# A change to a kernel

A Trainium2 kernel in raw Bass. Each change is traced through the code before it is run; then its result is given, and at the end why.

## The inputs

From the reference program:

~~~python
D_MODEL = 1024
BATCH = 1
SEQ = 1024
DEPTH = 1
N_META = 16
CHUNK = 128
Q_BLOCK = 128
PAD = CHUNK - N_META
D_SSD = 2 * D_MODEL
SSD_HEAD_DIM = 64
H_SSD = D_SSD // SSD_HEAD_DIM
SSD_GROUPS = 4
D_STATE = 128
CONV_K = 4
CONV_DIM = D_SSD + 2 * SSD_GROUPS * D_STATE
H_ATT = 16
ATT_HEAD_DIM = 64
D_ATT = H_ATT * ATT_HEAD_DIM
N_COLS = D_SSD + CONV_DIM + H_SSD + D_ATT + 3 * D_ATT + H_ATT + 2 * D_MODEL
EPS = 1e-6
PLE_DIM = 256
HEAD_DIM = 64
DIFF_HEADS = 4
DIFF_QK = 2 * HEAD_DIM
DIFF_V = 2 * HEAD_DIM
DIFF_WIDTH = DIFF_HEADS * DIFF_V
DIL_HEADS = 8
DIL_WIDTH = DIL_HEADS * HEAD_DIM
DIL_PATTERNS = ((128, 1), (512, 4), (2048, 16))
MIX_WIDTH = DIFF_WIDTH + DIL_WIDTH
NORM_EPS = 1e-6
MASK_VALUE = -1e30
IN_SPLIT_SIZES = (
    DIFF_HEADS * DIFF_QK,
    DIFF_HEADS * DIFF_QK,
    DIFF_WIDTH,
    DIL_WIDTH,
    DIL_WIDTH,
    DIL_WIDTH,
    MIX_WIDTH,
)
IN_WIDTH = sum(IN_SPLIT_SIZES)
_drawn_inputs = setup_inputs
def setup_inputs(seed=0):
    out = dict(first_inputs(seed))
    for name, value in second_inputs(seed + 1).items():
        if name != "x":
            out[name + "_2"] = value
    return out
def setup_inputs(seed=0):
    import zlib
    import numpy as np
    out = dict(_drawn_inputs(seed))
    spreads = {}
    factors = {'mix_norm_g_2': 6.635,
     'diff_q_norm_g_2': 8.0,
     'diff_k_norm_g_2': 8.0,
     'lambda_q1_2': 6.07,
     'lambda_k1_2': 4.399,
     'lambda_k2_2': 3.909,
     'diff_sub_norm_g_2': 8.0,
     'dil_q_norm_g_2': 8.0,
     'dil_k_norm_g_2': 8.0,
     'ple_norm_g_2': 8.0}
    for name, (base, spread) in spreads.items():
        noise = np.random.default_rng([zlib.crc32(name.encode()), seed]).standard_normal(out[name].shape)
        drawn = base * np.exp(spread * noise) if base else spread * noise
        out[name] = __import__('jax').numpy.asarray(drawn.astype(out[name].dtype))
    for name, factor in factors.items():
        out[name] = (out[name] * factor).astype(out[name].dtype)
    return out
~~~

## The kernel

This version passes the check below. Parts that the changes do not touch are left out, as marked.

~~~python
import concourse.bass as bass
from concourse import mybir
from contextlib import ExitStack
import math
F32 = mybir.dt.float32
F32R = mybir.dt.float32r
BF16 = mybir.dt.bfloat16
ALU = mybir.AluOpType
ACT = mybir.ActivationFunctionType
P = 128
D = 1024
T = 1024
META = 16
L = META + T
KT = D // P
CH = T // P
# ... lines 17 to 61 left out
        last = gemm_k(nc, out, w_hi, w_lo, a_hi(k), a_lo(k), k, kk)
# ... lines 63 to 66 left out
class Weights:
    def __init__(self, nc, ctx, src):
        self.nc, self.src, self.base = nc, src, -2
        self.raw = ctx.enter_context(nc.sbuf_tensor("w_raw", [P, 2, KT, P], F32))
        self.hi = ctx.enter_context(nc.sbuf_tensor("w_hi", [P, 2, KT, P], F32R))
        self.lo = ctx.enter_context(nc.sbuf_tensor("w_lo", [P, 2, KT, P], F32R))
# ... lines 73 to 87 left out
    def split(self, eng, i, per, n):
        m = i * per + (self.base + n + 2)
        r = n % 2
        eng.wait_ge(self.loaded[r], i * (8 * per) + 8 * (self.base + n - r + 2) + 16)
        eng.wait_ge(self.used, m + 1)
        eng.sem_inc(self.turns, 1)
        self.nc.gpsimd.tensor_scalar(self.hi[:, r], self.raw[:, r], 1.0, 1.0, ALU.mult, ALU.mult).then_inc(self.hi_done, 1)
        eng.wait_ge(self.hi_done, m + 1)
        self.nc.gpsimd.tensor_tensor(self.lo[:, r], self.raw[:, r], self.hi[:, r].bitcast(F32),
                                     ALU.subtract).then_inc(self.ready, 1)
        eng.wait_ge(self.ready, m + 1)
        eng.sem_inc(self.raw_free, 1)
    def wait(self, eng, i, per, n):
        eng.wait_ge(self.ready, i * per + (self.base + n + 1))
def least(eng, sem, n):
    if not isinstance(n, int) or n > 0:
        eng.wait_ge(sem, n)
# ... lines 105 to 117 left out
        ps = K.psum
# ... lines 119 to 221 left out
def ssd_phase(nc, K, u_hi, u_lo, sm):
    NCH, NP = CH + 1, 6 * 3
    with ExitStack() as ctx:
        sb = lambda n, sh, dt=F32: ctx.enter_context(nc.sbuf_tensor(n, sh, dt))
        W = K.W
# ... lines 227 to 244 left out
        y_ok, st_ok = s("y"), s("states")
# ... lines 246 to 271 left out
        ps = K.psum
# ... lines 273 to 327 left out
        def _(pe):
# ... lines 329 to 373 left out
            def one(g, more):
# ... lines 375 to 424 left out
                def outputs(c):
# ... lines 426 to 430 left out
                    for f in range(4):
                        at = lambda j: ps[64 * j:64 * j + 64, 512 * y_bank(c) + P * f:512 * y_bank(c) + P * (f + 1)]
# ... lines 433 to 477 left out
        def _(act):
# ... lines 479 to 492 left out
            def one(g, more):
# ... lines 494 to 571 left out
                def early_gate(i):
                    for h in range(2):
# ... lines 574 to 576 left out
                        nc.scalar.activation(z[:, i, 512 * h:512 * h + 512], bank(2 * i + h), ACT.Copy).then_inc(fill_ok, 1)
# ... lines 578 to 594 left out
            for j, (a, b) in enumerate(THIRDS):
                act.wait_ge(rows_mm, j + 1)
                nc.scalar.activation(rows[:, a:b], ps[0:SM, 512 * (3 + j):512 * (3 + j) + b - a], ACT.Copy).then_inc(rows_ok, 1)
            groups(act, one)
        @block.vector
        def _(dve):
# ... lines 601 to 646 left out
            def forget_rows():
# ... lines 648 to 655 left out
                stt(el[F].bitcast(F32R), ncT[F], -0.125, eh[F], ALU.mult, ALU.subtract).then_inc(el_ok, 1)
            nc.vector.memset(sgn[:, 0:SSD_H], 1.0)
            sc.link(nc.vector.memset(sgn[:, SSD_H:SM], -1.0))
            for g in range(GROUPS):
# ... lines 660 to 675 left out
                def make_xdt(c):
# ... lines 677 to 680 left out
                    if c >= 3:
                        dve.wait_ge(y_ok, g * 8 + c - 2)
# ... lines 683 to 690 left out
                def clamp(d):
                    dve.wait_ge(sums_in[d % 2], g * 64 + 16 * ((d + 1) // 2))
                    if d >= 4:
                        dve.wait_ge(y_ok, g * 8 + d - 3)
# ... lines 695 to 706 left out
                def carry(c):
# ... lines 708 to 712 left out
                    if c >= 2:
                        dve.wait_ge(y_ok, g * 8 + c - 1)
# ... lines 715 to 721 left out
                def skip(c):
                    a, b = chunk_cols(c)
                    dve.wait_ge(y_ok, g * 8 + c)
# ... lines 725 to 770 left out
def ssd_out_phase(nc, K, u_hi, u_lo, res, late):
    NY = 16
    with ExitStack() as ctx:
        sb = lambda n, sh, dt=F32: ctx.enter_context(nc.sbuf_tensor(n, sh, dt))
        W = K.W
# ... lines 776 to 783 left out
        ps = K.psum
# ... lines 785 to 816 left out
        def _(act):
# ... lines 818 to 822 left out
            def split(h, k):
                act.wait_ge(y_in[k // 4], 16 * h + 16)
                nc.scalar.activation(y_hi[:, k], yraw[:, k], ACT.Copy).then_inc(hi_ok, 1)
# ... lines 826 to 828 left out
            def finish(h, f):
# ... lines 830 to 832 left out
                nc.scalar.activation(res[:, f % 2], ps[:, 512 * (f % 4):512 * (f % 4 + 1)], ACT.Copy).then_inc(copied, 1)
                act.wait_ge(copied, h * 8 + f + 5)
                act.dma_start(out[h, f], res[:, f % 2]).then_inc(stored[f % 2], 16)
            def late_gate(i):
                for j in range(2):
# ... lines 838 to 841 left out
                    nc.scalar.activation(late[:, i, 512 * j:512 * j + 512], gate_bank(i, j), ACT.Copy).then_inc(gate_ok, 1)
# ... lines 843 to 868 left out
        def _(dve):
            for k in range(2 * NY):
                dve.wait_ge(hi_ok, k + 1)
                nc.vector.tensor_tensor(y_lo[:, k % NY], yraw[:, k % NY], y_hi[:, k % NY].bitcast(F32), ALU.subtract).then_inc(lo_ok, 1)
# ... lines 873 to 880 left out
def fox_phase(nc, K, u_hi, u_lo, fm):
# ... lines 882 to 912 left out
    with ExitStack() as ctx:
        sb = lambda n, sh, dt=F32: ctx.enter_context(nc.sbuf_tensor(n, sh, dt))
        W = K.W
# ... lines 916 to 930 left out
        st_ok, exp_ok, pv_ok, o_ok = s("scores"), s("exp"), s("values"), s("o_copied")
        acc_ok, sum_ok = s("accumulated"), s("summed")
        d_ok = s("sums_copied")
        z_ok, den_ok, num_ok, y_ok = s("z"), s("den"), s("num"), s("y")
# ... lines 935 to 937 left out
        ps = K.psum
        ST, MX, OB, FB = 0, 1024, 2048, 3072
# ... lines 940 to 989 left out
        def _(pe):
# ... lines 991 to 1046 left out
            def maxima(g, r, x):
# ... lines 1048 to 1055 left out
                for i, a, e, o in pieces[x]:
                    d0, d1 = max(a, META + P * i), min(e, META + P * (i + 1))
                    at = lambda j, c: MX + 512 * j + o + c - a
# ... lines 1059 to 1073 left out
            def values(p, x, more):
                h, kb = units[x]
                n, q0 = rows(h, kb), first(h, kb) - 512 * h
                if kb == 0:
                    pe.wait_ge(o_ok, p * 2 + h + 1)
# ... lines 1079 to 1143 left out
        def _(act):
            def empty(p, r, u, more=True):
# ... lines 1146 to 1160 left out
                if u in (Z0, Z1):
                    act.wait_ge(y_ok, p * 2 + u - Z0 + 1)
                dst = {0: q_hi[:, 1 - r, a - META:b - META], 1: k_hi[:, 1 - r, a:b], 2: zT[:, a - META:b - META], 3: vT[:, a:b]}[tile[u]]
                nc.scalar.activation(dst, bank(b - a), ACT.Copy).then_inc(proj_act, 1)
# ... lines 1165 to 1173 left out
            def query_rows(g, h):
                act.wait_ge(max_mm, g * NM + TURN[h] + 1)
                nc.scalar.activation(eq[:, 512 * h:512 * h + 512], ps[:, MX:MX + 512], ACT.Copy, scale=-8.0).then_inc(rows_ok, 1)
            def copy_out(p, h):
                act.wait_ge(pv_ok, p * NU + (5 if h == 0 else 14) + NU)
                act.wait_ge(y_ok, p * 2 + h + 2)
                nc.scalar.activation(num[:, :], ps[:, OB:OB + 512], ACT.Copy).then_inc(o_ok, 1)
            def copy_sums(p, h):
                act.wait_ge(sum_ok, p * 2 + h + 3)
                act.wait_ge(y_ok, p * 2 + h + 2)
                nc.scalar.activation(den[:, :], ps[:, OB + 512:OB + 1024], ACT.Copy).then_inc(d_ok, 1)
            def store(p, h):
                act.wait_ge(y_ok, p * 2 + h + 3)
# ... lines 1187 to 1225 left out
            act.sem_inc(o_ok, 1)
# ... lines 1227 to 1242 left out
        def _(dve):
            def low(p, r, u):
# ... lines 1245 to 1248 left out
                nc.vector.tensor_tensor(lo[:, 1 - r, c], u_bank(p, r, u, True, b - a), hi[:, 1 - r, c].bitcast(F32), ALU.subtract).then_inc(proj_low, 1)
# ... lines 1250 to 1273 left out
            def invert(p, h):
                dve.wait_ge(o_ok, p * 2 + h + 2)
                dve.wait_ge(d_ok, p * 2 + h + 3)
                nc.vector.reciprocal(den[:, :], den[:, :]).then_inc(den_ok, 1)
            def finish(p, h):
# ... lines 1279 to 1283 left out
                nc.vector.tensor_tensor(yt[:, h], num[:, :], zT[:, 512 * h:512 * h + 512], ALU.mult).then_inc(y_ok, 1)
# ... lines 1285 to 1310 left out
            dve.sem_inc(y_ok, 2)
# ... lines 1312 to 1332 left out
def merge_phase(nc, K, u_hi, u_lo, fm, h_hi, h_lo):
    with ExitStack() as ctx:
        sb = lambda n, sh, dt=F32: ctx.enter_context(nc.sbuf_tensor(n, sh, dt))
        W = K.W
# ... lines 1337 to 1342 left out
        y_in, hi_ok, lo_ok, p_in = [s(f"yin{k}") for k in range(4)], s("hi"), s("lo"), [s("pin0"), s("pin1")]
# ... lines 1344 to 1354 left out
        ps = K.psum
        def store(act, f):
            act.wait_ge(m_ok, f + 1)
            act.dma_start(K.s["merged"][f], pssd[:, f % 2]).then_inc(stored[f % 2], 16)
            if f + 2 < KT:
                act.wait_ge(stored[f % 2], 16 * (f // 2 + 1))
                act.dma_start(pssd[:, f % 2], K.s["pssd"][f + 2]).then_inc(p_in[f % 2], 16)
# ... lines 1362 to 1408 left out
        def _(act):
            def high(k):
                nc.scalar.activation(h_hi[:, k, 0:512], head(k), ACT.Copy).then_inc(mh_ok, 1)
            act.sem_inc(sig_ok, 4)
            nc.scalar.activation(den, ps[:, 2560:3072], ACT.Copy).then_inc(taken, 1)
            nc.scalar.activation(num, ps[:, 2048:2560], ACT.Copy).then_inc(taken, 1)
            for k in range(4):
                act.dma_start(raw[:, k], K.s["yatt"][k]).then_inc(y_in[k], 16)
            for k in range(2):
                act.dma_start(pssd[:, k], K.s["pssd"][k]).then_inc(p_in[k], 16)
            for k in range(KT):
# ... lines 1420 to 1422 left out
                nc.scalar.activation(y_hi[:, k], raw[:, k % 4], ACT.Copy).then_inc(hi_ok, 1)
# ... lines 1424 to 1464 left out
        def _(dve):
# ... lines 1466 to 1470 left out
            for k in range(KT):
# ... lines 1472 to 1476 left out
                nc.vector.tensor_tensor(y_lo[:, k], raw[:, k % 4], y_hi[:, k].bitcast(F32), ALU.subtract).then_inc(lo_ok, 1)
            def low(k):
                dve.wait_ge(mh_ok, k + 1)
                nc.vector.tensor_tensor(h_lo[:, k, 0:512], head(k), h_hi[:, k, 0:512].bitcast(F32), ALU.subtract).then_inc(ml_ok, 1)
            for f in range(KT):
                dve.wait_ge(p_in[f % 2], 16 * (f // 2 + 1))
# ... lines 1483 to 1502 left out
def post_phase(nc, K, a_hi, a_lo, o1, x1, row_of):
# ... lines 1504 to 1509 left out
    with ExitStack() as ctx:
        sb = lambda n, sh, dt=F32: ctx.enter_context(nc.sbuf_tensor("o_" + n, sh, dt))
        W = K.W
# ... lines 1513 to 1525 left out
        ps = K.psum
# ... lines 1527 to 1592 left out
        def _(act):
            def high(k):
                act.wait_ge(m_in[k], 16)
                nc.scalar.activation(a_hi[:, k, SECOND], raw[:, k], ACT.Copy).then_inc(hi_ok, 1)
            def root(n, src):
                nc.scalar.activation(rs[:, :], src, ACT.Sqrt, scale=1.0 / D, bias=K.eps[:, 0:1]).then_inc(rooted, 1)
            act.wait_ge(unit, 2)
            act.sem_inc(W.used, 1)
            for u in range(UNITS):
# ... lines 1602 to 1617 left out
                for k in highs_in.get(u, []):
                    act.wait_ge(un_ok, k + 1)
                    nc.scalar.activation(a_hi[:, k, FIRST], un[:, k % 2], ACT.Copy).then_inc(h_hi, 1)
# ... lines 1621 to 1629 left out
        def _(dve):
            tt = nc.vector.tensor_tensor
            def low(k):
                dve.wait_ge(hi_ok, k + 1)
                tt(a_lo[:, k, SECOND], raw[:, k], a_hi[:, k, SECOND].bitcast(F32), ALU.subtract).then_inc(lo_ok, 1)
            def invert(n):
                dve.wait_ge(rooted, n + 1)
                nc.vector.reciprocal(rs[:, :], rs[:, :]).then_inc(inverted, 1)
                dve.wait_ge(inverted, n + 1)
            def split(k):
                dve.wait_ge(h_hi, k + 1)
                tt(a_lo[:, k, FIRST], un[:, k % 2], a_hi[:, k, FIRST].bitcast(F32), ALU.subtract).then_inc(h_lo, 1)
# ... lines 1642 to 1675 left out
            split(KT - 1)
def mixers_phase(nc, K, u_hi, u_lo, strips, pt, S, V_p, acc0, o1, x1, row_of):
    PASSES, DIFF, U, SPAN = 8, 4, 16, 2 * T - P
    diff = lambda p: p < DIFF
    base = lambda p: U * min(p, DIFF) + U // 2 * max(p - DIFF, 0)
    UNITS = base(PASSES)
    pass_of = lambda X: (X // U, X % U) if X < base(DIFF) else (DIFF + (X - base(DIFF)) // 8, X % 8)
    AQ = T // 4
# ... lines 1684 to 1701 left out
    def smalls(p, x):
# ... lines 1703 to 1708 left out
            out.append(("N", p - 1, 1))
        if x == 9 and p >= 0 and diff(p):
# ... lines 1711 to 1717 stand in the diff
        if q < PASSES:
            if x in sums_of(q):
# ... lines 1720 to 1728 left out
    for p in range(-1, PASSES):
        for x in range(U):
            for it in smalls(p, x):
                number[it] = len(number)
    number[("D", PASSES - 1, 1)] = len(number)
    roots = {it: n for n, it in enumerate(it for it in number if it[0] in "SN")}
    is_late = lambda p, x, it: it[0] == "E" and x == 6 or it[0] in ("D", "P", "EB", "EP") or it[0] == "T" and (p < 0 or x == 13)
    def scored(p, x):
        if p >= DIFF:
            return base(p) + x // 2 if x % 2 == 0 else None
        X = U * p + x + 1
        return X if 0 <= X < base(DIFF) else None
    def valued(p, x):
        if 0 <= p < DIFF:
            return U * p + x
        if p >= DIFF and (x == U - 1 or x % 2 == 0 and x > 0):
            return base(p) + (7 if x == U - 1 else x // 2 - 1)
        return None
    def pieces(p, x):
# ... lines 1748 to 1753 left out
        at = pass_pieces if diff(p + 1) else {8: [0], 9: [1], 10: [2, 3], 11: [4, 5], 12: [6], 13: [7]}
        return [(p + 1, a) for a in at.get(x, [])]
    with ExitStack() as ctx:
        sb = lambda n, sh, dt=F32: ctx.enter_context(nc.sbuf_tensor("a_" + n, sh, dt))
        W = K.W
# ... lines 1759 to 1771 left out
        gfull, gfree, sfull, sfree = s("proj_full"), s("proj_free"), s("small_full"), s("small_free")
# ... lines 1773 to 1776 left out
        acc_ok, o_ok, den_ok, den_c, inv_ok, num_ok, y_ok, z_ok = (s(n) for n in ["sums_gathered", "o_copied", "den", "den_chain", "inverted", "num", "y", "z"])
# ... lines 1778 to 1783 left out
        ps = K.psum
        ST, MX, OB, GB = 0, 1024, 2048, 3072
        gbank = lambda n: ps[:, GB + 512 * (n % 2):GB + 512 * (n % 2) + 512]
# ... lines 1787 to 1791 left out
        def place_of(p, x, it):
            if it[0] in ("EB", "EP"):
# ... lines 1794 to 1802 stand in the diff
        pws = [t[:, :, :].rearrange("p h c -> p (h c)") for t in (un, sq)]
        p_chunks = strips[:, 0, 0:2 * P * (CH - 1)].rearrange("p (c n) -> p c n", n=2 * P)
        p_in = lambda c: p_chunks[:, c] if c < CH - 1 else strips[:, 1, 1536:1536 + 2 * P]
        p_hi, p_lo = (lambda k, h, o=o: u_hi[:, o + 2 * k + h, 512:T] for o in (0, 4))
# ... lines 1807 to 1809 left out
        mixed = lambda k: vT[:, k % 2] if k < LAST else zT[:, 2 * LAST % 4]
        ple = lambda f: (sq, un)[f % 2]
        p_got, w_got, pturn, p_hi_ok, p_lo_ok, w_hi_ok, w_lo_ok, ple_mm, ple_ok = (s(n) for n in
            ["p_in", "pw_in", "p_turned", "p_hi", "p_lo", "pw_hi", "pw_lo", "ple_mm", "ple_copied"])
# ... lines 1814 to 1820 stand in the diff
        strip_at = lambda i, c: T - P - P * i + c
        key_bank = lambda q, a: ST if q == 0 and a < 11 and a % 2 == 1 else MX
# ... lines 1823 to 1840 left out
        def least(eng, sem, n):
            if n > 0:
                eng.wait_ge(sem, n)
        @block.sync
        def _(sp):
# ... lines 1846 to 1854 left out
            def store(p, h):
                n = 2 * p + h
                sp.wait_ge(y_ok, n + 1 if diff(p) else 2 * p + 2)
# ... lines 1858 to 1871 left out
            for p in range(PASSES):
                q = p + 1
                if p == LAST:
                    sp.wait_ge(lo_ok, 4 * PASSES)
# ... lines 1876 to 1879 left out
                    sp.dma_start(p_in(CH - 1), tokens[:, CH - 1]).then_inc(p_got, 16)
                    sp.wait_ge(add_ok, base(LAST))
# ... lines 1882 to 1888 left out
                if p == LAST:
                    for k in range(LAST):
                        if k < 2:
                            sp.wait_ge(sfree, number[("P", LAST, 1)] + 1)
# ... lines 1893 to 1907 left out
            for i in range(4):
                sp.wait_ge(stored[i], 16 * len(range(i, 2 * PASSES, 4)))
        @block.gpsimd
        def _(pool):
            def split_rows(q, g):
# ... lines 1913 to 1917 left out
                at, new = slice(512 * (g % 2), 512 * (g % 2) + 512), un[:, c % 2]
                hi, lo = (t[:, at] if diff(q) else classes(t)[:, :, P * (g % 2):P * (g % 2) + P] for t in (hi, lo))
# ... lines 1920 to 1924 left out
                if g in (GQ0, GQ1) and q >= DIFF:
                    if q > DIFF:
                        pool.wait_ge(st_ok, base(q - 1) + 4)
                    nc.gpsimd.tensor_copy(tok[:, 0, at], un[:, c % 2]).then_inc(tok_ok, 1)
                pool.wait_ge(hi_ok, c + 1)
                nc.gpsimd.tensor_tensor(lo, new, hi.bitcast(F32), ALU.subtract).then_inc(lo_ok, 1)
# ... lines 1931 to 1936 left out
            for p in range(-1, PASSES):
                q = p + 1
                for x in range(U):
                    if q < PASSES and x in normed_at(q):
                        split_rows(q, normed_at(q)[x])
                    if q < PASSES and not diff(q) and x in (13, 14):
                        key_tokens(q, x - 13)
# ... lines 1944 to 1950 stand in the diff
            pool.wait_ge(w_got, 32)
            pool.wait_ge(gfull, 8 * PASSES)
            for i in range(2):
                raw, b = pws[i].rearrange("p (b c) -> p b c", b=2), slice(2 * i, 2 * i + 2)
# ... lines 1955 to 1961 stand in the diff
                n = 8 * q + place(q, g)
                a = 512 * (g % 2)
                if k == 0:
                    least(pe, gfree, n - 1)
# ... lines 1966 to 1973 left out
            def extra(it):
                kind, q, g = it
# ... lines 1976 to 1982 stand in the diff
                if kind == "S":
                    pe.wait_ge(sq_ok, number_of(q, g) + 1)
                    last = nc.tensor.matmul(bank, K.pairs[:, :], sq[:, number_of(q, g) % 2], start=True, stop=True)
                if kind == "N":
                    pe.wait_ge(o_ok, 2 * q + g + 1)
                    last = nc.tensor.matmul(bank, K.ones[:, :], den[:, :], start=True, stop=True)
                if kind == "T":
                    pe.wait_ge(gfree, 8 * q + place(q, GV0 + g) + 1)
                    if q > DIFF and g == 0:
                        pe.wait_ge(o_ok, 2 * q - 1)
                    for m in range(4):
                        last = nc.tensor.transpose(bank[:, P * m:P * m + P], vT[:, g, P * m:P * m + P], K.ident[:, :])
                if kind == "P":
                    for c in range(4):
                        last = nc.tensor.transpose(bank[:, P * c:P * c + P], turned(vT[:, g])[:, c], K.ident[:, :])
                if kind == "E":
                    pe.wait_ge(mn_ok, 4 * q + 2 * g + 2)
                    for m in range(4):
                        b = 4 * g + m
                        last = nc.tensor.transpose(bank[:, P * m:P * m + P], mn[:, 2 * b:2 * b + P], K.ident[:, :])
                if kind == "EB":
                    pe.wait_ge(ttr_ok, base(q) + 8)
                if kind in ("EB", "EP"):
                    for b in range(8):
                        n = 2 * b + (16 if kind == "EP" else 0)
                        to = ps[:, MX + P * b:MX + P * b + P]
                        last = nc.tensor.transpose(to, mn[:, n:n + P], K.ident[:, :])
                last.then_inc(sfull, 1)
            def keys(q, a):
# ... lines 2012 to 2016 left out
                if not diff(q):
# ... lines 2018 to 2021 left out
                    for s, b in enumerate(LISTS[a][1:]):
                        for j in range(2):
                            r, at = slice(64 * j, 64 * j + 64), MX + 512 * j + AQ * s
# ... lines 2025 to 2028 left out
                qs, ks = slice(P * i, P * i + P), slice(512 * f, 512 * f + 512)
# ... lines 2030 to 2035 left out
            def scores(X):
# ... lines 2037 to 2062 left out
                ks, qs = slice(P * kb, P * kb + P), slice(512 * h, 512 * h + 512)
                for t, (ka, qa) in enumerate([(k_hi, q_hi), (k_hi, q_lo), (k_lo, q_hi)]):
                    for j in range(2):
                        r = slice(64 * j, 64 * j + 64)
                        nc.tensor.matmul(out(j), ka[r, p % 2, ks], qa[r, p % 2, qs], start=(t == 0), stop=False)
# ... lines 2068 to 2071 left out
            def values(X):
# ... lines 2073 to 2081 left out
                if kb == 0:
                    least(pe, o_ok, 2 * p + h - 1)
                pe.wait_ge(w_ok, X + 1)
                nc.tensor.matmul(ps[:, OB + 512 * h:OB + 512 * h + 512], V[:, kb].rearrange("p t d -> p (t d)"),
                                 pt[:, X % 3, 0], start=(kb == 0), stop=(kb == 7)).then_inc(pv_ok, 1)
            def spread(X, p, u):
# ... lines 2088 to 2093 stand in the diff
                    pe.wait_ge(sfree, number[("P", p, 1)] + 1)
                pe.wait_ge(exp_ok, X + 1)
                for s, (kind, b) in enumerate(blocks(u)):
                    for h in range(2) if kind == "band" else [b // 4]:
                        for j in range(2):
                            out = ps[64 * j:64 * j + 64, OB + 512 * h:OB + 512 * h + 512].rearrange("p (c a) -> p c a", c=2)
# ... lines 2100 to 2104 left out
                                last = nc.tensor.matmul(out[:, b // 2 % 2], V_p[:, b // 2, b % 2, j], w,
                                                        start=False, stop=(b % 4 == 3), skip_group_check=True)
# ... lines 2107 to 2116 stand in the diff
                if n == 0:
                    pe.wait_ge(w_lo_ok, 2)
                    pe.wait_ge(p_lo_ok, 4)
                least(pe, ple_ok, n - 1)
                gemm(nc, gbank(n), of(pw_hi, f), of(pw_lo, f), lambda k: p_hi(k, h), lambda k: p_lo(k, h), kk=2).then_inc(ple_mm, 1)
            pe.sem_inc(gfull, 1)
            for p in range(-1, PASSES):
                q = p + 1
                for x in range(U):
                    X = scored(p, x)
                    gemms = share(q, x) if q < PASSES else []
# ... lines 2128 to 2146 left out
                    if len(gemms) < 3:
                        for it in late:
# ... lines 2149 to 2166 stand in the diff
                        pe.wait_ge(mix_lo, k + 1)
                    last = gemm_k(nc, ps[:, 512 * u:512 * u + 512], W.hi[:, u], W.lo[:, u], u_hi[:, k, 0:512], u_lo[:, k, 0:512], k)
                if u == 0 and LAST in ks:
                    last.then_inc(gfull, 1)
        @block.scalar
        def _(act):
            def empty(q, g):
# ... lines 2174 to 2177 left out
                if g <= GQ1:
# ... lines 2179 to 2182 left out
                    nc.scalar.activation(un[:, c % 2], gbank(n), ACT.Copy).then_inc(gfree, 1)
                elif g <= GV1:
# ... lines 2185 to 2190 left out
                    nc.scalar.activation(vT[:, g - GV0], gbank(n), ACT.Copy).then_inc(gfree, 1)
                else:
                    m = 2 * q + g - GZ0
                    least(act, stored[m % 4], 16 * (m // 4))
                    nc.scalar.activation(zT[:, m % 4], gbank(n), ACT.Copy).then_inc(gfree, 1)
            def serve(it):
                kind, q, g = it
                if kind == "EP":
                    return
                act.wait_ge(sfull, number[it] + 1)
                if kind == "S":
                    if number_of(q, g) >= 4 * q + 2:
                        act.wait_ge(un_ok, number_of(q, g) - 1)
                    if g == GK0 and q >= 2 and diff(q - 2):
                        act.wait_ge(den_c, 2 * q - 2)
                    halve(it, 64)
                if kind == "N":
                    if g == 0 and q + 1 < PASSES:
                        act.wait_ge(un_ok, 4 * q + 8)
                    halve(it, P)
                if kind == "D":
                    nc.scalar.activation(den[:, :], small(it), ACT.Copy).then_inc(sfree, 1)
                if kind == "T":
                    if q:
                        act.wait_ge(pv_ok, base(q - 1) + (12 + 4 * g if diff(q - 1) else 2 + 2 * g))
                    src = small(it).rearrange("p (c t d) -> p c t d", c=4, t=2)
                    nc.scalar.activation(V[:, 4 * g:4 * g + 4], src, ACT.Copy).then_inc(sfree, 1)
                if kind == "P":
                    act.wait_ge(pv_ok, base(q))
                    src = small(it).rearrange("p (c t d) -> p c t d", c=4, t=2)
                    nc.scalar.activation(V_p[:, :, g], src, ACT.Copy).then_inc(sfree, 1)
                if kind == "EB":
                    nc.scalar.activation(classes(junk), turned(ps[:, MX:MX + T]), ACT.Copy, scale=-8.0).then_inc(sfree, 1)
                if kind == "E":
                    least(act, st_ok, 16 * (q - 1) + 8 + 8 * g)
                    nc.scalar.activation(eq[:, g], small(it), ACT.Copy, scale=-8.0).then_inc(sfree, 1)
# ... lines 2227 to 2258 left out
            def copy_out(p, h):
                n = 2 * p + h
                act.wait_ge(pv_ok, base(p) + (8 + 8 * h if diff(p) else 6 + 2 * h))
                least(act, y_ok, n)
                o = ps[:, OB + 512 * h:OB + 512 * h + 512]
                if diff(p):
                    nc.scalar.activation(den[:, :], o, ACT.Square)
                nc.scalar.activation(num[:, :], o, ACT.Copy).then_inc(o_ok, 1)
            def gates(q):
                act.wait_ge(gfree, 8 * q + 8)
# ... lines 2269 to 2272 left out
            def root_x(n, bank):
                nc.scalar.activation(num[:, :], bank, ACT.Sqrt, scale=1.0 / D, bias=K.eps[:, 0:1]).then_inc(rootx, 1)
            def squares_x(ks):
                for k in ks:
# ... lines 2277 to 2279 left out
            def highs_x(ks):
                for k in ks:
                    act.wait_ge(unx_ok, k + 1)
                    nc.scalar.activation(u_hi[:, k, 512:T], unx(k), ACT.Copy).then_inc(hix_ok, 1)
# ... lines 2284 to 2293 left out
                if x == 4:
                    highs_x(range(3, KT))
# ... lines 2296 to 2302 stand in the diff
                else:
                    act.wait_ge(y_ok, 2 * PASSES)
                nc.scalar.activation(u_hi[:, k, 0:512], mixed(k), ACT.Copy).then_inc(mix_hi, 1)
            def take_ple(n):
                f, h = n // 2, n % 2
                act.wait_ge(ple_mm, n + 1)
                least(act, ple_st[f % 2], 16 * (f // 2))
                nc.scalar.activation(ple(f)[:, h], gbank(n), ACT.Copy).then_inc(ple_ok, 1)
                if h == 1:
                    act.wait_ge(ple_ok, n + 1)
                    act.dma_start(K.s["ple"][f], ple(f).rearrange("p h c -> p (h c)")).then_inc(ple_st[f % 2], 16)
            act.wait_ge(cleared, 1)
            for p in range(-1, PASSES):
                q = p + 1
                for x in range(U):
# ... lines 2318 to 2324 left out
                    if x == 13 and q < PASSES and diff(q):
                        logs(q, 0)
                    late = [it for it in smalls(p, x) if is_late(p, x, it)]
# ... lines 2328 to 2335 stand in the diff
                    if X is not None:
                        exps(X)
# ... lines 2338 to 2344 stand in the diff
                        if it[0] in "SN":
                            inverse_root(it)
                    for g, k in share(q, x) if q < PASSES else []:
# ... lines 2348 to 2351 left out
                            row_sums(n, a // 2)
                    if p >= 0 and x == (10 if diff(p) else 7):
# ... lines 2354 to 2362 stand in the diff
            act.wait_ge(gfull, 8 * PASSES + 1)
            act.sem_inc(W.used, 1)
        @block.vector
        def _(dve):
            tt, stt = nc.vector.tensor_tensor, nc.vector.scalar_tensor_tensor
# ... lines 2368 to 2374 stand in the diff
            def add(X):
                p, u = pass_of(X)
# ... lines 2377 to 2385 left out
                for s, (kind, b) in enumerate(blocks(u)):
                    at = slice(AQ * s, AQ * s + AQ)
                    last = tt(shaped(pt[:, X % 3, :, at], kind), shaped(bank[:, :, at], kind), bias_of(p, kind, b), ALU.add)
# ... lines 2389 to 2425 left out
            def reach(q, a):
# ... lines 2427 to 2432 left out
                for s, n in enumerate(LISTS[a][1:]):
                    kind, b = list_block(a, n)
                    row = 2 * n if kind == "band" else 16 + 2 * b
                    for j in range(2):
                        at = 512 * j + AQ * s
# ... lines 2438 to 2441 left out
            def merge_rows(q):
# ... lines 2443 to 2445 left out
                stt(eq[:, :, :].rearrange("p h c -> p (h c)"), ps[:, MX:MX + T], -8.0, junk, ALU.mult, ALU.min).then_inc(sfree, 1)
# ... lines 2447 to 2449 left out
            def lse_rows(q, h):
# ... lines 2451 to 2458 left out
                tt(rows, ln[:, q % 2, i], nm[:, q % 2, i], ALU.subtract).then_inc(lse_c, 1)
# ... lines 2460 to 2465 left out
                tt(lows(1)[:, i], rows, high.bitcast(F32), ALU.subtract).then_inc(mn_ok, 1)
                dve.wait_ge(mn_ok, 2 * n + 2)
            def accumulate(X):
# ... lines 2469 to 2472 left out
                if u == 0 and p > DIFF:
                    dve.wait_ge(sfull, number[("D", p - 1, 1)] + 1)
# ... lines 2475 to 2489 left out
            def invert(p, h, part):
                dve.wait_ge(sfree, number[("D", p, h)] + 1)
                c = slice(256 * part, 256 * part + 256)
                nc.vector.reciprocal(den[:, c], den[:, c]).then_inc(inv_ok, 1)
# ... lines 2494 to 2499 left out
            def finish(p, h):
                n = 2 * p + h
                m = n % 4
                if diff(p):
                    dve.wait_ge(den_c, n + 1)
                    stt(num[:, :], num[:, :], K.outgain[:, 0:1], den[:, :], ALU.mult, ALU.mult).then_inc(num_ok, 1)
                else:
                    dve.wait_ge(inv_ok, 2 * (n - 2 * DIFF) + 2)
                    tt(num[:, :], num[:, :], den[:, :], ALU.mult).then_inc(num_ok, 1)
                dve.wait_ge(num_ok, n + 1)
                if not diff(p):
                    dve.wait_ge(z_ok, 2 * p + 2)
                    o = num[:, :].rearrange("p (c a) -> p c a", c=2)
# ... lines 2513 to 2515 left out
                    last.then_inc(y_ok, 1)
                    return
                dve.wait_ge(z_ok, n + 1)
                tt(zT[:, m], num[:, :], zT[:, m], ALU.mult).then_inc(y_ok, 1)
# ... lines 2520 to 2532 left out
            def low_x(k):
                dve.wait_ge(hix_ok, k + 1)
                tt(u_lo[:, k, 512:T], unx(k), u_hi[:, k, 512:T].bitcast(F32), ALU.subtract).then_inc(lox_ok, 1)
# ... lines 2536 to 2547 left out
            for p in range(-1, PASSES):
                q = p + 1
                for x in range(U):
# ... lines 2551 to 2560 stand in the diff
                        lse_rows(q, 0)
                    if p >= 1 and x == 2 and diff(p - 1):
                        root_step(p - 1, 1)
                    if p >= 1 and x == 3:
# ... lines 2565 to 2571 stand in the diff
                    for n, a in pieces(p, x):
                        maxima(n, a)
                    if X is not None and X < base(DIFF):
                        weigh(X)
                    elif X is not None:
                        accumulate(X)
                    if x == 15 and q < PASSES and not diff(q):
# ... lines 2579 to 2586 stand in the diff
            low_mix(LAST)
def tail_phase(nc, K, xr, a_hi, a_lo):
# ... lines 2589 to 2591 left out
    with ExitStack() as ctx:
        sb = lambda n, sh, dt=F32: ctx.enter_context(nc.sbuf_tensor("t_" + n, sh, dt))
        W = K.W
# ... lines 2595 to 2609 left out
        ps = K.psum
# ... lines 2611 to 2617 left out
        def _(sp):
            def residual(ks):
                for k in ks:
# ... lines 2621 to 2686 left out
        def _(act):
            def high(k):
                act.wait_ge(mix_in[k], 16)
                nc.scalar.activation(a_hi[:, k, 512:T], raw[:, k], ACT.Copy).then_inc(hi_ok, 1)
            def root(h):
                act.wait_ge(summed, h + 1)
                least(act, scaled, KT * h)
                nc.scalar.activation(rs[:, :], bank(SUM + h), ACT.Sqrt, scale=1.0 / D, bias=K.eps[:, 0:1]).then_inc(rooted, 1)
            def normed_high(h, k):
                act.wait_ge(scaled, KT * h + k + 1)
                nc.scalar.activation(a_hi[:, k, 512 * h:512 * h + 512], un[:, k % 2], ACT.Copy).then_inc(r_hi, 1)
            def back(v):
                act.wait_ge(turned, v + 1)
                least(act, stored[v % 4], 16 * (v // 4))
                nc.scalar.activation(raw[:, v % 4], bank(TURN + v % 2), ACT.Copy).then_inc(copied, 1)
# ... lines 2702 to 2731 left out
        def _(dve):
            tt = nc.vector.tensor_tensor
            def low(k):
                dve.wait_ge(hi_ok, k + 1)
                tt(a_lo[:, k, 512:T], raw[:, k], a_hi[:, k, 512:T].bitcast(F32), ALU.subtract).then_inc(lo_ok, 1)
            def invert(h):
                dve.wait_ge(rooted, h + 1)
                nc.vector.reciprocal(rs[:, :], rs[:, :]).then_inc(inverted, 1)
                dve.wait_ge(inverted, h + 1)
            def normed(h, ks):
# ... lines 2742 to 2745 left out
                for k in ks:
                    dve.wait_ge(r_hi, KT * h + k + 1)
                    tt(a_lo[:, k, c], un[:, k % 2], a_hi[:, k, c].bitcast(F32), ALU.subtract).then_inc(r_lo, 1)
# ... lines 2749 to 2754 left out
            for u in range(UNITS):
# ... lines 2756 to 2763 left out
                at = xr[:, u % KT, half_of(u)]
                tt(at, at, unit_bank(u), ALU.add).then_inc(added, 1)
# ... lines 2766 to 2770 left out
            for v in range(UNITS):
# ... lines 2772 to 2778 left out
                at = xr[:, v % KT, half_of(v)]
                tt(at, at, gate[:, v % 2], ALU.add).then_inc(sum_ok, 1)
def program(nc, d, s):
    K = Kernel(d, s)
    with ExitStack() as top:
        sb = lambda n, sh, dt=F32: top.enter_context(nc.sbuf_tensor(n, sh, dt))
        K.psum = top.enter_context(nc.psum_tensor("psum", [P, 4096], F32))
        K.ident, K.ones = sb("ident", [P, P]), sb("ones", [P, P])
        K.eps = sb("eps", [P, 1])
        K.pairs = sb("pairs", [P, P])
        K.neglam, K.outgain = sb("neglam", [P, 1]), sb("outgain", [P, 1])
        K.gains = sb("gains", [P, 4 * KT])
        K.W = Weights(nc, top, K.d["w_all"])
# ... lines 2792 to 2794 left out
        K.kept = top.enter_context(nc.semaphore("xT_kept"))
        K.pssd_st = [top.enter_context(nc.semaphore(f"pssd_stored{r}")) for r in range(2)]
# ... lines 2797 to 2819 left out
        with ExitStack() as two:
            sb2 = lambda n, sh, dt=F32: two.enter_context(nc.sbuf_tensor(n, sh, dt))
            SPAN = 2 * T - P
# ... lines 2823 to 2854 left out
    I = {k: np.asarray(v) for k, v in inputs.items()}
# ... lines 2856 to 2933 left out
~~~

## The check

Each version is built for the chip and then run in the instruction-level simulator with its race detector on. The run must end, and the outputs must be finite and agree with the reference within bounds. A version can fail by a data race, a semaphore race, a deadlock, NaN or inf, wrong values, a read of memory that it has not written, or a refusal by the build. The simulator fills memory that was never written with NaN and refuses most reads of bytes that still belong to an earlier tile.

## Change 1, to the kernel above

~~~diff
--- before.py
+++ after.py
@@ -1711,7 +1711,7 @@
             out.append(("N", p, 0))
         if x == 0 and p >= 1 and not diff(p - 1):
             out.append(("D", p - 1, 1))
-        if x == 13 and p >= 0 and not diff(p):
+        if x == (11 if p == PASSES - 1 else 13) and p >= 0 and not diff(p):
             out.append(("D", p, 0))
         if x in (0, 2) and p >= 0 and not diff(p):
             out.append(("P", p, x // 2))
@@ -1794,9 +1794,9 @@
                 return MX
             if p < DIFF:
                 return OB + 512 * (x < 8)
-            return MX if x < 9 else OB
+            return MX if x < 9 or p == PASSES - 1 else OB
         placed = {it: place_of(p, x, it) for p in range(-1, PASSES) for x in range(U) for it in smalls(p, x)}
-        placed[("D", PASSES - 1, 1)] = OB + 512
+        placed[("D", PASSES - 1, 1)] = MX
         small = lambda it: ps[:, placed[it]:placed[it] + 512]
         ms = lambda it: vT[:, (number_of(it[1], it[2]) if it[0] == "S" else 1 - it[2]) % 2]
         halves = sb("minus_half_eps", [P, 1])
@@ -1814,7 +1814,8 @@
         ple_st = [s(f"ple_stored{i}") for i in range(2)]
         LAST = PASSES - 1
         MIX_AT = {5 + k: k for k in range(LAST)}
-        TURN_AT, PLE_AT = {0: 0, 2: 1}, {x: [0, 1] if x == 4 else [x - 3] for x in range(4, U)}
+        PLE_AT = {x: [x - 3] for x in range(3, U)}
+        turn_bank = lambda k, h: GB + 512 * h if k == 0 else (MX + 512, OB)[h]
         y2 = lambda it: sq[:, 1] if it[0] == "N" else vT[:, 0] if it[2] == GQ1 else den[:, :]
         sqx = lambda k: (acc0[:, 1], zT[:, 3], V[:, 4:8].rearrange("p c t d -> p (c t d)"))[k % 3]
         unx = lambda k: den[:, :] if k % 2 else zT[:, 2]
@@ -1944,7 +1945,7 @@
                     if p < 0:
                         if x in opening:
                             W.split(pool, 0, 0, opening[x])
-                    elif x == 0:
+                    elif x == 0 and p < LAST:
                         W.split(pool, 0, 0, 4 * p + 7)
                     elif x in (4, 8, 12) and q < PASSES:
                         W.split(pool, 0, 0, 4 * q + 3 + x // 4)
@@ -1955,7 +1956,8 @@
                 nc.gpsimd.tensor_copy(pw_hi[:, b], raw).then_inc(w_hi_ok, 1)
                 pool.wait_ge(w_hi_ok, i + 1)
                 nc.gpsimd.tensor_tensor(pw_lo[:, b], raw, pw_hi[:, b].bitcast(F32), ALU.subtract).then_inc(w_lo_ok, 1)
-            W.split(pool, 0, 0, 36)
+            for n in (35, 36):
+                W.split(pool, 0, 0, n)
         @block.tensor
         def _(pe):
             def project(q, g, k):
@@ -1976,7 +1978,8 @@
                 least(pe, sfree, number[it])
                 bank = small(it)
                 if kind == "D":
-                    pe.wait_ge(o_ok, 2 * q + g + 1)
+                    if placed[it] != MX:
+                        pe.wait_ge(o_ok, 2 * q + g + 1)
                     pe.wait_ge(acc_ok, 16 * (q - DIFF) + 12 + 4 * g)
                     for j in range(2):
                         last = nc.tensor.matmul(bank[64 * j:64 * j + 64], K.ones[:, 0:64], S[:, j, 512 * g:512 * g + 512], start=True, stop=True)
@@ -2088,6 +2091,8 @@
                 if u == 0:
                     pe.wait_ge(sfree, number[("EP", p, 0)] + 1)
                     pe.wait_ge(o_ok, 2 * p)
+                    if p == LAST:
+                        pe.wait_ge(p_lo_ok, 4)
                 if u == 2:
                     pe.wait_ge(sfree, number[("T", p, 1)] + 1)
                 if u == 4:
@@ -2107,10 +2112,11 @@
                 last.then_inc(pv_ok, 1)
             def turn_p(k):
                 pe.wait_ge(p_got, 32)
-                pe.wait_ge(gfree, 8 * PASSES)
-                least(pe, p_lo_ok, 2 * k)
+                if k == 0:
+                    pe.wait_ge(gfree, 8 * PASSES)
                 for c in range(CH):
-                    last = nc.tensor.transpose(ps[:, GB + P * c:GB + P * (c + 1)], p_in(c)[:, P * k:P * (k + 1)], K.ident[:, :])
+                    at = turn_bank(k, c // 4) + P * (c % 4)
+                    last = nc.tensor.transpose(ps[:, at:at + P], p_in(c)[:, P * k:P * (k + 1)], K.ident[:, :])
                 last.then_inc(pturn, 1)
             def embed(n):
                 f, h = n // 2, n % 2
@@ -2149,18 +2155,20 @@
                             extra(it)
                     for qa in todo:
                         keys(*qa)
-                    if p == LAST and x in TURN_AT:
-                        turn_p(TURN_AT[x])
+                    if p == LAST and x == 0:
+                        turn_p(0)
+                        turn_p(1)
                     if p == LAST and x in PLE_AT:
                         for n in PLE_AT[x]:
                             embed(n)
                     if valued(p, x) is not None:
                         values(valued(p, x))
+            for n in (13, 14):
+                embed(n)
             extra(("D", PASSES - 1, 1))
-            for n in range(13, 2 * KT):
-                embed(n)
+            embed(15)
             pe.wait_ge(add_ok, UNITS)
-            for u, ks in ((0, range(LAST)), (1, range(4)), (0, [LAST]), (1, range(4, KT))):
+            for u, ks in ((0, range(LAST)), (1, range(2)), (0, [LAST]), (1, range(2, KT))):
                 W.wait(pe, 0, 0, 36 + u)
                 for k in ks:
                     if u == 0:
@@ -2296,7 +2304,7 @@
             def high_p(k):
                 act.wait_ge(pturn, k + 1)
                 for h in range(2):
-                    nc.scalar.activation(p_hi(k, h), ps[:, GB + 512 * h:GB + 512 * h + 512], ACT.Copy).then_inc(p_hi_ok, 1)
+                    nc.scalar.activation(p_hi(k, h), ps[:, turn_bank(k, h):turn_bank(k, h) + 512], ACT.Copy).then_inc(p_hi_ok, 1)
             def high_mix(k):
                 if k < LAST:
                     act.wait_ge(mix_in[k % 2], 16 * (k // 2) + 16)
@@ -2328,8 +2336,11 @@
                     for it in smalls(p, x):
                         if it not in late:
                             serve(it)
-                    if p == LAST and x - 1 in TURN_AT:
-                        high_p(TURN_AT[x - 1])
+                    if p == LAST and x == 0:
+                        serve(("D", LAST - 1, 1))
+                    if p == LAST and x == 1:
+                        high_p(0)
+                        high_p(1)
                     if p == LAST and x - 1 in PLE_AT:
                         for n in PLE_AT[x - 1]:
                             take_ple(n)
@@ -2338,7 +2349,8 @@
                     if p == LAST and x in MIX_AT:
                         high_mix(MIX_AT[x])
                     for it in late:
-                        serve(it)
+                        if it != ("D", LAST - 1, 1):
+                            serve(it)
                     if p < 0:
                         lead(x)
                     for it in smalls(p, x):
@@ -2354,9 +2366,10 @@
                         gates(p)
             take_ple(12)
             copy_out(PASSES - 1, 1)
+            for n in (13, 14):
+                take_ple(n)
             serve(("D", PASSES - 1, 1))
-            for n in range(13, 2 * KT):
-                take_ple(n)
+            take_ple(15)
             high_mix(LAST)
             for f in range(2):
                 act.wait_ge(ple_st[f], 64)
@@ -2368,7 +2381,7 @@
             def low_p(k):
                 for h in range(2):
                     dve.wait_ge(p_hi_ok, 2 * k + h + 1)
-                    tt(p_lo(k, h), ps[:, GB + 512 * h:GB + 512 * h + 512], p_hi(k, h).bitcast(F32), ALU.subtract).then_inc(p_lo_ok, 1)
+                    tt(p_lo(k, h), ps[:, turn_bank(k, h):turn_bank(k, h) + 512], p_hi(k, h).bitcast(F32), ALU.subtract).then_inc(p_lo_ok, 1)
             def low_mix(k):
                 dve.wait_ge(mix_hi, k + 1)
                 tt(u_lo[:, k, 0:512], mixed(k), u_hi[:, k, 0:512].bitcast(F32), ALU.subtract).then_inc(mix_lo, 1)
@@ -2551,10 +2564,13 @@
                     X = scored(p, x)
                     if X is not None:
                         add(X)
+                    if p == LAST and x == 1:
+                        low_p(0)
+                        low_p(1)
                     if p >= 1 and not diff(p - 1) and x in (1, 2):
                         invert(p - 1, 1, x - 1)
-                    if p >= 0 and not diff(p) and x in (14, 15):
-                        invert(p, 0, x - 14)
+                    if p >= 0 and not diff(p) and x - (12 if p == LAST else 14) in (0, 1):
+                        invert(p, 0, x % 2)
                     if x == 5 and p >= 0 and diff(p):
                         lse_rows(p, 1)
                     if x == 13 and q < PASSES and diff(q):
@@ -2565,7 +2581,7 @@
                         finish(p - 1, 1)
                     if p >= 0 and x == 10 and diff(p):
                         root_step(p, 0)
-                    if p >= 0 and x == (14 if diff(p) else 15):
+                    if p >= 0 and x == (14 if diff(p) or p == LAST else 15):
                         finish(p, 0)
                     if q < PASSES and x in normed_at(q):
                         scale(q, normed_at(q)[x])
@@ -2579,8 +2595,6 @@
                         merge_rows(q)
                     if p == LAST and x in MIX_AT:
                         low_mix(MIX_AT[x])
-                    if p == LAST and x - 1 in TURN_AT:
-                        low_p(TURN_AT[x - 1])
             for part in range(2):
                 invert(PASSES - 1, 1, part)
             finish(PASSES - 1, 1)
~~~

### Trace

1. The diff in order.
 - `smalls`: in pass 7, `("D",7,0)` moves from x=13 to x=11.
 - `place_of`: every small of pass 7 sits in MX (bank 2), and `("D",7,1)` moves from OB+512 to MX.
 - Constants: `PLE_AT` becomes x-3 for x=3..15. `turn_bank` is GB/GB+512 for k=0 and MX+512/OB for k=1.
 - Pool: split 35 leaves x=0 of pass 7 and runs after the `pw_lo` work, before split 36.
 - PE `extra`: a "D" placed at MX no longer waits on `o_ok`.
 - PE `spread`: u=0 of pass 7 waits `p_lo_ok` 4.
 - PE `turn_p`: both k run at x=0, into banks 6,7 and 3,4.
 - PE tail: embed 13, 14, then D(7,1), then embed 15. The final gemm's k ranges change.
 - ACT: `high_p` reads `turn_bank`. D(6,1) is served before the exps of x=0, both `high_p` run at x=1, and the tail is reordered.
 - DVE: `low_p` reads `turn_bank` at x=1. `invert(7,0)` moves to x=12,13 and `finish(7,0)` to x=14.

2. Do the transposes of k=1 overwrite live data in bank 4? D(6,0) was placed at OB, since p=6 and x=13. D(6,1) at x=0 of pass 7 first runs `least(pe, sfree, number[it])`, which covers the service of D(6,0), itself gated on `o_ok` 13. `turn_p` is issued later on PE. The h=0 output of pass 6 has therefore been copied and D(6,0) read. Closed by that `least`.

3. Bank 3, MX+512. The EB/EP transposes of pass 7 use all of MX. Their x is among left-out lines; if they precede D(6,1) in `number`, the same `least` covers them. P(7,0) and P(7,1) use MX, bank 2, only. Bank 3 is reused by no printed small of pass 7.

4. Reuse after the turn. `spread` at x=2 (u=0) writes OB after `pe.wait_ge(p_lo_ok, 4)`, and each `low_p` read follows `p_hi_ok`, so four increments end both the ACT and the DVE reads. `embed(0)` at x=3 waits `w_lo_ok` 2 and `p_lo_ok` 4 before writing GB. ACT reaches `high_p` at x=1 and DVE reaches `low_p` at x=1, neither needing PE's x=2. No cycle.

5. Turn inputs: `turn_p(0)` waits `p_got` 32 and `gfree` 64, and `turn_p(1)` follows in PE order. `p_hi` lies in the second half of `u_hi`, whose projection readers finished before `gfree` 64. Closed.

6. Weights. `W.wait(pe,0,0,36)` needs ready >= base+37; split 34 brings base+37, split 35 base+38, split 36 base+39. Split 34 runs at (6, x=12) since 4*7+3+3=34. Splits 35 and 36 follow `w_lo_ok`, in the same order as before. Split 36 still depends on the `W.used` increment after `gfull` 65, which follows `(0,[LAST])`; the earlier `(1, range(2))` needs only split 35. No deadlock.

7. D(6,1) served early. PE needs `acc_ok` 16*2+12+4=48, reached by the last accumulate of pass 6, whose exps ACT issued at (6, x=14). PE does not need exps(88) for it. Then `den` is rewritten: `finish(6,0)` must have read it. `copy_out(6,1)` runs `least(act, y_ok, 13)`, but its call site is left out. The printed loop has no call from `for it in smalls` through the MIX step, and its natural place is the left-out start of x=0.

8. D(7,0) at x=11: PE waits `acc_ok` 48+12=60. At two increments a unit (16 over 8 units) this is met by unit 5, accumulated at x=10. ACT rewrites `den` at x=11; `finish(6,1)` read it at DVE x=3, and exps of later units follow later DVE adds. The old data is safe.

9. What else did D(7,0) order? `finish(7,0)` executes
 `dve.wait_ge(inv_ok, 2 * (n - 2 * DIFF) + 2)` with n=14, so 14, then `tt(num[:, :], num[:, :], den[:, :], ALU.mult)`.
 It has no wait on `o_ok`. `num` is written by `copy_out(7,0)` on ACT, incrementing `o_ok`. Before the change the order came through D: PE waited `o_ok` 15 before the D matmul, ACT served it, DVE's `invert` waited `sfree`, and `inv_ok` followed. Now D(7,0) is in MX, so `if placed[it] != MX` skips that wait, and its service at x=11 comes before the copy.

10. When can the copy run? It waits `pv_ok` 88+6=94, meaning `spread` of unit 93 (u=5). `valued(7,12)` gives 12//2-1=5, so PE issues it at the end of x=12. ACT's copy therefore cannot precede D's service at x=11 without stalling that service itself. Its call is on a left-out line; x=13 fits, one step after the last value, as the h=1 copy follows the unit of x=15.

11. Does another DVE wait close this? At x=12 come `add(94)`, `invert` part 0 and `accumulate(94)`; at x=13 `invert` part 1; at x=14 `add(95)`, then `finish(7,0)`, with `accumulate(95)` only after it. `exp_ok` 95 belongs to ACT x=12, before a copy at x=13. `add(95)` needs scores(95) from PE at x=14. PE's `embed(10)` at x=13 needs `ple_ok` 9, which is `take_ple(8)` at ACT x=12. `take_ple(9)`, at ACT x=13, is required only by `embed(11)` at PE x=14, a late item of that step. `low_mix` ends at x=11. No printed line orders the copy before the multiply. `z_ok` is waited after the multiply, and gates run at x=7. If the hidden call stood at the start of x=12, `accumulate(94)` could supply an order through ACT's queue; that is the one escape.

12. `finish(7,1)`: D(7,1) is served after `copy_out(7,1)` on ACT's strict FIFO, `invert` waits its `sfree`, and `copy_out(7,1)` waits `y_ok` 15 before touching `num`. `finish(6,1)` likewise relies on D(6,1) served after its copy. These keep their order.

13. The tail: embed 13 needs `ple_ok` 12, given by `take_ple(11)` in the loop; embed 14 needs 13, embed 15 needs 14. ACT takes 12, then copies, then 13, 14, D, 15, matching PE. No cycle.

14. Weighing: the new bank reuse is closed by `p_lo_ok` 4 and `sfree`. The write of `num` in `copy_out(7,0)` against the read and overwrite in `finish(7,0)` lost its only printed order. The forecast is a data race on `num`, with the unseen call site as the main doubt.

Verdict before the run: it fails with a data race (chance of passing: 34 in 100).

### Result

The version failed with a data race.

~~~text
RaceCondition: Single-core race (core 0)
READ(a_num) without proper synchronization with prior op WRITE(a_num) which is Activation instruction #1636, but this READ is only synchronized with Activation instructions through #1635.
Prior Instruction I-24850 : ACT Activation wait:S[a_y]>=14 out=[dt.float32@a_num_set:[[512, 128], [1, 512]]] in=[dt.float32@psum_set+2048:[[4096, 128], [1, 512]], 0, 1, 0] func=ActivationFunctionType.Copy  update:S[a_o_copied]++1
Current Instruction I-26555 : DVE TensorTensor wait:S[a_inverted]>=14 out=[dt.float32@a_num_set:[[512, 128], [1, 512]]] in=[dt.float32@a_num_set:[[512, 128], [1, 512]], dt.float32@a_den_set:[[512, 128], [1, 512]]] op=AluOpType.mult  update:S[a_num]++1
~~~

## Trying a fix

Step 9 found it: Activation #1636 writes `a_num` in `copy_out(7,0)`; the DVE read I-26555 in `finish(7,0)` waits only `a_inverted` 14. Skipping `o_ok` for MX, with D(7,0) served at x=11 before the copy, removed the order. Letting `finish` wait `o_ok` `n + 1` itself restores the order; this also covers every MX-placed h=1 case.

~~~diff
--- before.py
+++ after.py
@@ -2519,4 +2519,5 @@
                 else:
                     dve.wait_ge(inv_ok, 2 * (n - 2 * DIFF) + 2)
+                    dve.wait_ge(o_ok, n + 1)
                     tt(num[:, :], num[:, :], den[:, :], ALU.mult).then_inc(num_ok, 1)
                 dve.wait_ge(num_ok, n + 1)
~~~

For n=14 the new wait needs `o_ok` 15, the increment of the copy named in the message, so the multiply follows the write. That copy needs `pv_ok` 94 and `y_ok` 14, neither produced by `finish(7,0)`, so a cycle is unlikely. The early D matmul stays. The main risk is a second fault in the rearranged tail, such as a bank reuse or a late `den` write that the first race hid. Chance of passing: 79 in 100.

The patched version passed the check.

The run confirms that the `o_ok` wait in `finish` removes the reported race and that no other fault shows in the simulator; the patched version was not run on a chip. It cures the fault and gives up no part of the change. VectorE waits only for the copy it reads. For h=1 cases the wait likely repeats an order held through ScalarE's queue, which rests on unseen call sites. The printed code shows no other place that must be mended.

## Why change 1 failed

The rule comes from the message and the code: a read by another engine needs an order after the write it reads, by a wait of its own or through a chain of waits. The Trainium skill's architecture overview says that engines run in parallel and unsynchronised access to the same memory is a real hazard. Before the change, PE's wait before D(7,0) reached `finish` through ScalarE's `den` copy, `sfree`, `invert` and `inv_ok`.

On a chip. It could multiply old or half-written `num`, or have the late copy overwrite the product. Not run.

The trace in hindsight. The forecast was right, by the real cause. Steps 9 to 11 decided it. Step 10's x=13 for the copy is a guess about a left-out call, and step 11 kept one escape, a call at the start of x=12 ordered through `accumulate(94)`. The failing run settles that doubt: no such order existed. Steps 3, 7 and 12 also rest on left-out lines, the last two on where `copy_out(6, 1)` is called. The patched version's pass reports no fault there, but it does not show where those calls stand.

To carry over. When a change drops a wait, for instance because an instruction moved to another PSUM bank, follow that semaphore through every later consumer in the chain: here the wait guarding a bank also ordered an SBUF copy (`num`) before a VectorE read two engines away.
